# A change to a kernel

A Trainium2 kernel in raw Bass. Each change is traced through the code before it is run; then its result is given, and at the end why.

## The inputs

From the reference program:

~~~python
D_MODEL = 1024
BATCH = 1
SEQ = 256
DEPTH = 1
CHUNK = 64
MIX_WIDTH = D_MODEL
CONV_WIDTH = MIX_WIDTH // 2
CONV_KSIZE = 31
RW_WIDTH = MIX_WIDTH - CONV_WIDTH
RW_HEAD_DIM = 64
RW_HEADS = RW_WIDTH // RW_HEAD_DIM
LORA_W = 64
LORA_A = 64
LORA_G = 128
RW_PROJ = 3 * RW_WIDTH + LORA_W + LORA_A + LORA_G
IN_PROJ = 2 * CONV_WIDTH + RW_PROJ
PEER_HEADS = 8
PEER_NKEYS = 128
PEER_TOPK = 16
PEER_QDIM = 256
PEER_N_EXPERTS = PEER_NKEYS * PEER_NKEYS
PEER_TOKEN_BLOCK = 128
ALPHA = (2.0 * DEPTH) ** 0.25
BETA = (8.0 * DEPTH) ** -0.25
LN_EPS = 1e-5
GN_EPS = 64e-5
MEM_LEN = 256
HEAD_DIM = 64
EPS = 1e-6
CONV_CH = D_MODEL // 4
MOBA_WIDTH = D_MODEL // 2
N_MOBA_HEADS = MOBA_WIDTH // HEAD_DIM
GLA_WIDTH = D_MODEL // 4
N_GLA_HEADS = 4
GLA_DV = GLA_WIDTH // N_GLA_HEADS
GLA_DK = GLA_DV // 2
GLA_KEY_WIDTH = N_GLA_HEADS * GLA_DK
GLA_GATE_RANK = 16
GLA_GATE_NORMALIZER = 16.0
GLA_CHUNK = 64
MOBA_BLOCK = 256
MOBA_TOPK = 3
MOBA_QCHUNK = 32
CONV_K = 3
N_XATTN_HEADS = 4
def setup_inputs(seed=0):
    out = dict(first_inputs(seed))
    for name, value in second_inputs(seed + 1).items():
        if name != "x":
            out[name + "_2"] = value
    return out
def setup_inputs(seed=0):
    import zlib
    import numpy as np
    out = dict(_drawn_inputs(seed))
    spreads = {}
    factors = {'cond_b': 3.762,
     'conv_b': 6.8,
     'conv_ln_g': 8.0,
     'conv_ln_b': 8.0,
     'rw_w2': 8.0,
     'rw_a0': 8.0,
     'rw_kk': 8.0,
     'rw_ka': 7.241,
     'rw_rk': 3.635,
     'rw_lnx_g': 8.0,
     'rw_lnx_b': 8.0,
     'sc_conv_b_2': 6.086,
     'gla_b_gate_2': 8.0,
     'gla_norm_g_2': 3.992,
     'norm_xattn_g_2': 8.0,
     'norm_mem_g_2': 7.272,
     'ffn_conv_b_2': 23.459,
     'norm_ffn_g_2': 8.0}
    for name, (base, spread) in spreads.items():
        noise = np.random.default_rng([zlib.crc32(name.encode()), seed]).standard_normal(out[name].shape)
        drawn = base * np.exp(spread * noise) if base else spread * noise
        out[name] = __import__('jax').numpy.asarray(drawn.astype(out[name].dtype))
    for name, factor in factors.items():
        out[name] = (out[name] * factor).astype(out[name].dtype)
    return out
~~~

## The kernel

This version passes the check below. Parts that the changes do not touch are left out, as marked.

~~~python
from contextlib import ExitStack
import math
import concourse.bass as bass
from concourse import mybir
F32 = mybir.dt.float32
U32 = mybir.dt.uint32
F32R = mybir.dt.float32r
ALU = mybir.AluOpType
ACT = mybir.ActivationFunctionType
AX = mybir.AxisListType.X
P = 128
SEQ = 256
# ... lines 13 to 15 left out
CHUNK = 64
# ... lines 17 to 21 left out
NHEAD = 8
HD = 64
NKEYS = 128
PEER_H = 8
TOPK = 16
ALPHA = 2.0 ** 0.25
DECAY_SCALE = math.exp(-0.5)
LN_EPS, GN_EPS, RMS_EPS = 1e-5, 64e-5, 1e-6
LOWEST = -3.0e38
FF = 2752
FF_PAIRS = -(-FF // P)
PROJ = ("gqk", "v1", "q0", "ch", "q1", "k0", "k1", "v0", "gv", "go", "cc", "cb")
SLOTS = 4
SLOT = 4096
BANKS = 8
PARAM_LOADS = 37
LAST = SEQ // P * PEER_H - 1
V_ON_DVE = 4
WARM = 5
RW_ORDER = (6, 2, 3, 0, 1, 4, 5)
SPLIT_IN = (("in_conv", 3), ("in_conv", 0), ("in_conv", 1), ("in_rw", 6), ("in_rw", 2), ("in_rw", 3))
MOD_ORDER = (2, 0, 3, 1, 4, 5, 6, 7, 8, 9, 10, 11)
MOD_BESIDE = {2: 4, 4: 5, 8: 6, 16: 7}
LEVELS = (2, 4, 8, 16, 32)
TAPS_BESIDE = {2: 2, 4: 3, 8: 3}
PAIR_HEADS = ((0, 2), (1, 3), (4, 6), (5, 7))
PLACE = {h: 2 * p + i for p, two in enumerate(PAIR_HEADS) for i, h in enumerate(two)}
# ... lines 49 to 54 stand in the diff
    return [(("mod", b), "dve" if b < 4 else "act")]
JOBS = [(("c_T",), "act")]
for _b in (2, 0):
    JOBS += part_jobs(_b) + modulation_jobs(_b)
JOBS += part_jobs(3)
JOBS += [(("x_T", t, 0), "act") for t in range(NT)]
JOBS += modulation_jobs(3) + part_jobs(1) + modulation_jobs(1) + [(("x_T", t, 1), "act") for t in range(NT)]
JOBS += [(("in_conv", 2), "act"), (("params",), "act")] + [(("in_conv", i), "dve" if i < 2 else "act") for i in (3, 0, 1)]
JOBS += [(("in_rw", i), "dve") for i in RW_ORDER[:2]]
JOBS += [((n, i), "act") for n in ("lora_w", "lora_a") for i in range(2)]
JOBS += [(("in_rw", 3), "dve")] + [(("lora_g", i), "act") for i in range(2)]
JOBS += [(("in_rw", 0), "dve"), (("kk_sq",), "act"), (("in_rw", 1), "dve")] + [(("kk_n", j), "dve") for j in range(NPAIR)]
JOBS += [(("in_rw", i), "dve") for i in (4, 5)]
JOBS += [(("rw_T", n, t), "act") for n in ("kkd", "kend", "bend") for t in range(NT)]
JOBS += [(("pair", 0, p), "dve") for p in range(len(PAIR_HEADS))]
JOBS += [(("bonus", i), "dve") for i in range(2)] + [(("rw_T", "v", t), "act") for t in range(NT)]
JOBS += [(("pair", 1, p), "dve") for p in range(len(PAIR_HEADS))]
for _t in range(NT):
    JOBS += [(("mv", _t), "act"), (("inv_T", _t), "act"), (("inv_move", _t), "act")]
# ... lines 74 to 98 left out
JOBS += [(("query", 4), "act"), (("query", 5), "act"), (("scores", 4), "act")]
JOBS += [(("query", 6), "act"), (("scores", 5), "act"), (("query", 7), "act"), (("scores", 6), "act"), (("scores", 7), "act")]
# ... lines 101 to 129 left out
def assign_banks():
    bank_of, before = {}, {}
    job_in, kept, turn = [None] * BANKS, set(), 0
    for job, _ in JOBS:
# ... lines 134 to 145 left out
        if job in bank_of:
            kept.remove(bank_of[job])
            continue
        ahead = BEGINS_AHEAD.get(job, [])
        for j in ahead + [job]:
# ... lines 151 to 157 left out
            if j in ahead:
                kept.add(b)
# ... lines 160 to 172 left out
for _tile in RAW_TILES:
    RAW_AT.append((COLS, sum(n for _, n in _tile)))
# ... lines 175 to 177 left out
def weight_blocks():
    blocks = [(("cond", 2), 0, ("modp", 2)), (("cond", 0), 1, ("modp", 0)), (("cond", 3), 2, ("modp", 3)),
# ... lines 180 to 186 left out
              (("held", "keys"), 2, ("scores", 7)), (("wq", 0), 1, ("query", 1, 1)),
# ... lines 188 to 198 left out
def block_kernel(nc, A, out):
    ctx = ExitStack()
    with ctx:
        sems, counts = {}, {}
        def sem(name):
            if name not in sems:
                sems[name] = ctx.enter_context(nc.semaphore(name))
            return sems[name]
# ... lines 207 to 210 left out
        emptied = {"act": sem("emptied_by_act"), "dve": sem("emptied_by_dve"), "dots": sem("u_free"), "conv": sem("conv_ready")}
# ... lines 212 to 217 left out
        for t in range(NT):
            turn["h2_P", t] = ("dots", (t + 1) * PEER_H * TOPK)
# ... lines 220 to 226 left out
        def was_emptied(eng, *name):
            by, n = turn[name]
            eng.wait_ge(emptied[by], n)
# ... lines 230 to 248 left out
        iota = sb("iota", [P, TOPK])
# ... lines 250 to 255 left out
        st = sb("st", [P, 64])
# ... lines 257 to 261 left out
        arena = sb("arena", [P, ARENA])
# ... lines 263 to 309 left out
        chunk_decay = st[:, 32:48].rearrange("p (a b) -> p a b", b=NCH)
# ... lines 311 to 316 left out
        keysT = ring[:, 2, 0:2 * PEER_H * P].rearrange("p (a b) -> p a b", b=P)
        q_of = ring[:, 2, 2 * PEER_H * P:2 * PEER_H * P + 4 * SEQ].rearrange("p (a b c) -> p a b c", a=2, b=2)
        memx = ring[:, 2, 0:NT * D].rearrange("p (a b) -> p a b", b=D)
        memT = ring[:, 2, NT * D:].rearrange("p (a b) -> p a b", b=SEQ)
        s12 = at(0, NT * PEER_H + 1, 2 * NKEYS)
# ... lines 322 to 326 left out
        TK = 23808
        tk = at(TK, 2, NKEYS)
        cand = at(TK + 256, TOPK, TOPK)
        hit = at(TK + 512, 2, TOPK, TOPK)
        SM = 22784
        best = at(SM, 2, TOPK)
        best_i = at(SM + 32, 2 * TOPK).bitcast(U32).rearrange("p (a b) -> p a b", b=TOPK)
        best_f = at(SM + 64, 2, TOPK)
        sc = at(SM + 96, TOPK)
        sc_i = at(SM + 112, TOPK).bitcast(U32)
        half_i = at(SM + 128, 2 * TOPK).bitcast(U32).rearrange("p (a b) -> p a b", b=TOPK)
        half_f = at(SM + 160, 2, TOPK)
        picked = at(SM + 192, 2, TOPK)
        gate_e = at(SM + 224, TOPK)
# ... lines 341 to 344 left out
        stage = at(SM + 864, 2 * TOPK).bitcast(U32).rearrange("p (a b) -> p a b", b=TOPK)
        experts = at(SM + 304, (NT * PEER_H + 1) * TOPK).bitcast(U32)
        gates = at(SM + 592, (NT * PEER_H + 1) * TOPK)
# ... lines 348 to 377 left out
        top, total = at(28128, NHEAD, NT), at(28144, NHEAD, NT)
# ... lines 379 to 435 left out
        for name, s, _ in BLOCKS:
# ... lines 437 to 451 left out
        def loaded(eng, *name):
            s, n, _ = place[name]
# ... lines 454 to 468 left out
        def _(sp):
# ... lines 470 to 472 left out
            for name, s, free_after in BLOCKS:
# ... lines 474 to 481 left out
                if name == ("w_lr",):
                    sp.wait_ge(sem("v_in_7"), 2 * NT * PEER_H * 16)
# ... lines 484 to 490 left out
        def _(pool):
# ... lines 492 to 516 left out
            for e in range(2):
                h = slice(HD * e, HD * e + HD)
# ... lines 519 to 534 left out
            for e in range(2):
                own = slice(CHUNK * e, CHUNK * e + CHUNK)
# ... lines 537 to 545 left out
            for i, back in enumerate((0, -P, 0)):
                v = alibi[:, i * P:(i + 1) * P]
                step(g.iota(v, pattern=[[1, P]], base=back, channel_multiplier=-1, allow_small_or_imprecise_dtypes=True))
# ... lines 549 to 551 left out
            step(g.iota(iota[:, :], pattern=[[1, TOPK]], base=0, channel_multiplier=0, allow_small_or_imprecise_dtypes=True))
# ... lines 553 to 558 left out
            def add_taps(n):
                for k in range(tap["k"], tap["k"] + n):
                    pool.wait_ge(sem("tap_ready"), k)
                    signal(g.tensor_tensor(conv[:, 2:4, :], conv[:, 2:4, :], taps(k), ALU.add), sem("taps_added"))
# ... lines 563 to 565 left out
            for i, b in enumerate(LEVELS):
                for t in range(NT):
# ... lines 568 to 571 left out
                    signal(g.tensor_tensor(off_t[:, i % 2, t, :, :], pairs[:, t, :, 0, :],
                                           level[:, i + 1, :].unsqueeze(1).to_broadcast([P, NHEAD, CHUNK]), ALU.mult),
# ... lines 574 to 576 left out
            def copy_rows(n):
                pool.wait_ge(sem("experts_ready"), n + 1)
                g.tensor_copy(stage[:, n % 2, :], experts[:, n * TOPK:(n + 1) * TOPK]).then_inc(sem("staged"), 1)
            def gather(n):
                pool.wait_ge(sem("staged"), n + 1)
                for r in range(2):
                    left = (2 * n + r - 1) * 8
                    for j in range(8):
# ... lines 585 to 587 left out
                        g.indirect_dma_start(u_rows[:, j, :], None, A["peer_u"], bass.IndirectOffsetOnAxis(ap=row, axis=0)
                                             ).then_inc(sem(f"u_in_{j}"), 16)
                    for j in range(8):
# ... lines 591 to 593 left out
                        g.indirect_dma_start(v_rows[:, j, :], None, A["peer_v"], bass.IndirectOffsetOnAxis(ap=row, axis=0)
                                             ).then_inc(sem(f"v_in_{j}"), 16)
                        if (r, j) == (1, 3) and n < LAST:
                            copy_rows(n + 1)
            copy_rows(0)
            for n in range(LAST + 1):
                gather(n)
        @block.tensor
        def _(pe):
# ... lines 603 to 671 left out
            def split_in(kind, i):
# ... lines 673 to 676 left out
                for e in range(2):
                    f = slice(e * P, (e + 1) * P)
# ... lines 679 to 741 left out
            low_rank("lora_w", slice(0, 64), 0, 12)
            low_rank("lora_a", slice(64, P), 0, 12)
            in_rw(3)
            low_rank("lora_g", slice(0, P), 512, 13)
# ... lines 746 to 753 left out
            for j in range(NPAIR):
                b, rows = begin("kk_n", j), slice(32 * j, 32 * j + 32)
# ... lines 756 to 761 left out
            half_of = lambda n: slice(CHUNK * n, CHUNK * n + CHUNK)
# ... lines 763 to 854 left out
            def state_in(*chunks):
                banks = {c: begin("psi", c) for c in chunks}
                for h in range(NHEAD):
                    out_ = half_of(h % 2), slice(HD * (h // 2), HD * (h // 2) + HD)
                    ch = slice(h * HD, (h + 1) * HD)
# ... lines 860 to 921 left out
            for t in range(NT):
# ... lines 923 to 926 left out
                for c in range(max(2 * t, 1), 2 * t + 2):
                    src = psi[:, 0, :, :] if c == 1 else state[:, c - 2, :, :]
                    half = CHUNK * (c % 2)
# ... lines 930 to 976 left out
            def scores(h, *t):
# ... lines 978 to 1151 left out
            for j in range(NPAIR):
                b = begin("att_o", j)
                for e in range(2):
                    i, ch = 2 * j + e, slice(HD * e, HD * e + HD)
                    was_emptied(pe, "att_T", i)
                    vh = slice(HD * i, HD * i + HD)
# ... lines 1158 to 1162 left out
            def mixed_out(t, i, between=None):
                lo = low("w_out_2", i).rearrange("p (k n) -> p k n", n=512)
                pe.wait_ge(sem(f"out2_split_{i}"), 1)
                b, tok = (early if between else begin)("out2", t, i), slice(t * P, (t + 1) * P)
                for k in (2, 3, 4, 5, 6, 7, 0, 1):
# ... lines 1168 to 1171 left out
                    elif k == 0:
                        pe.wait_ge(sem("y2_split"), 2)
                        if between:
                            between()
# ... lines 1176 to 1187 left out
            def mem_scores(t):
                was_emptied(pe, "xq", t)
                two = [begin("xs", t, e) for e in range(2)]
                for j in range(2):
                    for e in range(2):
                        ch = slice(HD * e, HD * e + HD)
# ... lines 1194 to 1248 left out
            def down(kt, t, i):
                n = min(P, FF - kt * P)
                w = low("down", kt // 4)[0:n, (kt % 4) * D:(kt % 4 + 1) * D]
                tok, half = slice(t * P, (t + 1) * P), slice(i * 512, i * 512 + 512)
                return products(acc[t, i], (hi_ff[0:n, kt, tok], lo_ff[0:n, kt, tok]), (hi_down[0:n, down_part(kt), half], w[:, half]),
# ... lines 1254 to 1268 left out
        def _(act):
# ... lines 1270 to 1283 left out
            def std(t, e, scale=1.0):
                n_std["n"] += 1
                act.wait_ge(sem("var_ready"), n_std["n"])
                signal(fn(st[:, 4 + t:5 + t], st[:, 2 * t + 1:2 * t + 2], ACT.Sqrt, bias=eps[:, e:e + 1], scale=scale),
# ... lines 1288 to 1292 left out
            for e, tile in enumerate(RAW_TILES):
                at_ = 0
                for name, n in tile:
# ... lines 1296 to 1306 left out
                    else:
                        flat = A[name]
                        while len(flat.shape) > 1:
                            flat = flat.rearrange("a b -> (a b)") if len(flat.shape) == 2 else flat.rearrange("a b c -> (a b) c")
                        loads.setdefault(e, []).append((raw[at_:at_ + n, e, :], flat.rearrange("(a b) -> a b", b=P)))
# ... lines 1312 to 1328 left out
            for i in range(2):
                for t in range(NT):
                    k, tok = slice(4 * i, 4 * i + 4), slice(t * P, (t + 1) * P)
# ... lines 1332 to 1485 left out
            def query(h, *t):
                tok, n = (slice(t[0] * P, t[0] * P + P), P) if t else (slice(0, SEQ), SEQ)
                if h >= 2:
                    computed(act, "scores", h - 2, *(t if h < 6 and t else (NT - 1,) if h < 6 else ()))
# ... lines 1490 to 1492 left out
            def scores(h, *t):
                if t:
                    computed(act, "scores", h, *t)
                    empty(fn(s12[:, h + PEER_H * t[0], :], bank("scores", h, *t)[:, 0:2 * NKEYS], ACT.Copy), "scores", h, *t)
                else:
                    take(s12[:, h:h + PEER_H + 1:PEER_H, :], "scores", h)
            def soft(heads):
                act.wait_ge(sem("best_ready"), heads)
                fn(gate_e, sc, ACT.Exp, bias=st[:, 50:51], accum_out=st[:, 51:52]).then_inc(sem("soft_ready"), 1)
            def gate_diagonals(n, r):
                act.wait_ge(sem("gates_ready"), n + 1)
                act.nop(nofuse=True)
                act.drain()
                for j in range(8):
                    fn(gate_diag[:, j, :], ident[:, :], ACT.Copy, scale=gates[:, bass.ds(n * TOPK + (8 * r + j), 1)])
            def activate(n, between=None):
                for r in range(2):
                    act.wait_ge(sem("u_free"), n * 16 + 8 * (r + 1))
                    fn(gz[:, r, :], z[:, r, :], ACT.Gelu).then_inc(sem("gelu_ready"), 1)
                    act.drain()
                    if not isinstance(n, int) or n * 2 + r > 1:
                        act.wait_ge(sem("v_free"), n * 16 + 8 * (r - 1))
                    first = V_ON_DVE if isinstance(n, int) and (n, r) == (LAST, 1) else 0
# ... lines 1516 to 1519 left out
                    if not (isinstance(n, int) and n == LAST):
# ... lines 1521 to 1525 left out
                    if between:
                        between(r)
            def queries_beside_0(r):
                query(4 + r)
                if r:
                    scores(4)
            def queries_beside_1(r):
                if r == 0:
                    query(6)
                    scores(5)
                    query(7)
                    scores(6)
                    scores(7)
            input_T(0)
            std(1, 0)
            for what, h in FIRST_SCORES:
                query(h, 0) if what == "query" else scores(h, 0)
                if (what, h) == ("query", 1):
                    soft(1)
                elif (what, h) == ("scores", 1):
                    std(1, 0)
            input_T(1)
            for what, h in FIRST_SCORES:
                query(h, 1) if what == "query" else scores(h, 1)
# ... lines 1550 to 1570 left out
            for t in range(NT):
                if t:
                    for tm in range(NT):
                        std(tm, 2, 1.0 / D)
                    activate(t * PEER_H, memory)
                with act.Fori(2 if t == 0 else t * PEER_H + 1, PEER_H if t == 0 else LAST) as n:
                    activate(n)
            activate(LAST)
# ... lines 1579 to 1590 left out
            def high_h(name, t):
                for i in range(2):
                    k, tok = slice(4 * i, 4 * i + 4), slice(t * P, (t + 1) * P)
# ... lines 1594 to 1629 left out
            for h in range(NHEAD):
                for t in range(NT):
                    p = sc2[:, h, 0:P] if t == 0 else sc2[:, h, P:3 * P]
                    ins = fn(p, p, ACT.Exp, bias=top[:, h, t:t + 1], accum_out=total[:, h, t:t + 1])
# ... lines 1634 to 1643 left out
            def mixed_high(n):
                act.wait_ge(sem("mix2_ready"), n)
                k = (slice(6, 8), slice(0, 2))[n - 1]
# ... lines 1647 to 1675 left out
            def mem_exp(t):
                act.wait_ge(sem("xs_max_ready"), t + 1)
                for e in range(2):
                    for j in range(2):
                        h = 2 * j + e
                        ins = fn(xs[:, h, t, :], bank("xs", t, e)[:, j * SEQ:(j + 1) * SEQ], ACT.Exp, bias=top[:, h, t:t + 1],
# ... lines 1682 to 1752 left out
        def _(dve):
# ... lines 1754 to 1761 left out
            def rstd(t):
                n_std["n"] += 1
                dve.wait_ge(sem("std_ready"), n_std["n"])
                step(v.reciprocal(st[:, 6 + t:7 + t], st[:, 4 + t:5 + t]))
# ... lines 1766 to 1771 left out
            def statistics(src, t, i):
                bn = st[:, 8 + 12 * t:20 + 12 * t].rearrange("p (a b) -> p a b", b=6)
                step(v.bn_stats(bn[:, i, :], src[:, i * 512:(i + 1) * 512]))
            def mean_and_variance(t):
                signal(v.bn_aggr(st[:, 2 * t:2 * t + 2], st[:, 8 + 12 * t:20 + 12 * t]), sem("var_ready"))
            def centred(dst, src, t):
                return v.tensor_scalar(dst, src, st[:, 2 * t:2 * t + 1], st[:, 6 + t:7 + t], ALU.subtract, ALU.mult)
            def mean_square(junk, src, t):
                signal(v.scalar_tensor_tensor(out=junk, in0=src, scalar=1.0, in1=src, op0=ALU.mult, op1=ALU.mult,
                                              accum_out=st[:, 2 * t + 1:2 * t + 2]), sem("var_ready"))
            def mod_bias(i):
# ... lines 1783 to 1786 left out
                empty(v.scalar_tensor_tensor(out=mod_sum, in0=cond_b, scalar=ident[:, i:i + 1], in1=bank("modp", i), op0=ALU.mult,
                                             op1=ALU.add), "modp", i)
# ... lines 1789 to 1798 left out
            for i in range(2):
                half = slice(i * 512, i * 512 + 512)
                computed(dve, "mod", 2 + i)
                for t in range(NT):
                    ins = v.scalar_tensor_tensor(out=xn[:, t, half], in0=bank("mod", 2 + i), scalar=1.0, in1=xn[:, t, half],
                                                 op0=ALU.add, op1=ALU.mult)
# ... lines 1805 to 1808 left out
                for t in range(NT):
                    ins = v.tensor_tensor(xn[:, t, half], xn[:, t, half], bank("mod", i), ALU.add)
# ... lines 1811 to 1813 left out
            for n, (i, t) in enumerate((i, t) for i in range(2) for t in range(NT)):
                k, tok = slice(4 * i, 4 * i + 4), slice(t * P, (t + 1) * P)
                dve.wait_ge(sem("h1_high"), n + 1)
                signal(v.tensor_tensor(lo_h1[:, k, tok], hT[:, k, tok], hi_h1[:, k, tok], ALU.subtract), sem("h1_split"))
            def in_low(p):
                (w, _), (dst, _) = in_columns(slot, *SPLIT_IN[p]), in_columns(low, *SPLIT_IN[p])
# ... lines 1820 to 1824 left out
            step(v.tensor_scalar(keep_ka[:, :], col[:, COL["rw_ka"]:COL["rw_ka"] + 4], -1.0, 1.0, ALU.mult, ALU.add))
            signal(v.tensor_scalar(keep_mu[:, :], col[:, COL["mu_shift"]:COL["mu_shift"] + 14], -1.0, 1.0, ALU.mult, ALU.add),
# ... lines 1827 to 1833 left out
            def shift(i):
                dve.wait_ge(sem("shift_kept"), RW_ORDER.index(i) + 1)
                for e in range(2):
                    f = 2 * i + e
                    ins = v.scalar_tensor_tensor(out=rw[:, f, 1:SEQ], in0=bank("in_rw", i)[:, e * SEQ:e * SEQ + SEQ - 1],
                                                 scalar=col_of("mu_shift", f), in1=rw[:, f, 1:SEQ], op0=ALU.mult, op1=ALU.add)
# ... lines 1840 to 1843 left out
            def convolve(n):
                for k in range(tap["n"], min(tap["n"] + n, CONV_K)):
                    settled()
                    for j in (0, 1):
                        u, w = u_pad[:, j, k:k + SEQ], col_of("conv_w", 4 * k + j)
                        if k == 0:
                            ins = v.tensor_scalar(conv_acc[:, j, :], u, w, col_of("conv_b", j), ALU.mult, ALU.add)
                        else:
                            dst = conv if k == CONV_K - 1 else conv_acc
                            ins = v.scalar_tensor_tensor(out=dst[:, j, :], in0=u, scalar=w, in1=conv_acc[:, j, :], op0=ALU.mult, op1=ALU.add)
# ... lines 1854 to 1857 left out
            decay_b = st[:, 32:48].unsqueeze(2).to_broadcast([P, NPAIR * NCH, CHUNK])
# ... lines 1859 to 1865 left out
            for j in range(NPAIR):
                step(v.tensor_tensor_scan(cum[:, j, :], restart[:, :], sig_w[:, j, :], 0.0, ALU.mult, ALU.add))
# ... lines 1868 to 1870 left out
            for j in range(NPAIR):
                step(v.tensor_scalar(kend[:, j, :], rate_a[:, j, :], col_of("rw_ka", j), keep_ka[:, j:j + 1], ALU.mult, ALU.add))
# ... lines 1873 to 1909 left out
            heads = lambda m: m.unsqueeze(1).to_broadcast([P, NHEAD, CHUNK])
            mask = earlier_c.rearrange("p a b -> p (a b)").unsqueeze(1).to_broadcast([P, 4, P])
            for t in range(NT):
# ... lines 1913 to 1925 left out
                signal(v.tensor_tensor(invT[:, t, :, :], invT[:, t, :, :], heads(ident_c), ALU.add), sem("inv_start"))
            was_emptied(dve, "rw_T", "bend", 1)
            for c in (1, 2):
                step(v.tensor_tensor(phi[:, c - 1, :, :], ident_c.unsqueeze(1).to_broadcast([P, NPAIR, HD]),
                                     chunk_decay[:, :, c:c + 1].to_broadcast([P, NPAIR, HD]), ALU.mult))
            convolve(3)
            mod_bias(MOD_BESIDE[2])
            for blk in LEVELS:
                for t in range(NT):
                    for name, m in (("inv_n", inv), ("inv_t", invT)):
                        if name == "inv_n" and blk == 32:
                            continue
# ... lines 1938 to 1940 left out
                        empty(v.tensor_tensor(part, part, more, ALU.add), name, t, blk)
# ... lines 1942 to 1945 left out
            def add_change(c):
                computed(dve, "phi", c)
                empty(v.tensor_tensor(phi[:, c - 1, :, :], phi[:, c - 1, :, :],
                                      bank("phi", c)[:, 0:NPAIR * HD].rearrange("p (a b) -> p a b", b=HD), ALU.add), "phi", c)
            def add_read(t):
                for e in range(2):
                    computed(dve, "rdw", t, e)
                    empty(v.tensor_tensor(rdw[:, t, :, e * CHUNK:(e + 1) * CHUNK],
                                          bank("rdw", t, e)[:, 0:NPAIR * CHUNK].rearrange("p (a b) -> p a b", b=CHUNK),
                                          kr[:, :, t, 1, e * CHUNK:(e + 1) * CHUNK], ALU.add), "rdw", t, e)
            def add_state(c):
                computed(dve, "state", c)
                was_emptied(dve, "psi", c)
                empty(v.tensor_tensor(state[:, c - 1, :, :], bank("state", c)[:, 0:NPAIR * HD].rearrange("p (a b) -> p a b", b=HD),
                                      psi[:, c, :, :], ALU.add), "state", c)
# ... lines 1961 to 1967 left out
            empty(v.tensor_tensor(conv, conv, bank("conv_mean")[:, 0:SEQ].unsqueeze(1).to_broadcast([P, 4, SEQ]), ALU.subtract),
                  "conv_mean")
            for t in range(NT):
                computed(dve, "y_state", t)
                was_emptied(dve, "y_local", t, 1)
                s = slice(0 if t else CHUNK, P)
                y = y_rw[:, :, t * P:(t + 1) * P][:, :, s]
                empty(v.tensor_tensor(y, y, bank("y_state", t).rearrange("p (a b) -> p a b", b=P)[:, :, s], ALU.add), "y_state", t)
# ... lines 1976 to 1984 left out
            signal(v.tensor_tensor(conv, conv, conv_r.unsqueeze(1).to_broadcast([P, 4, SEQ]), ALU.mult), sem("conv_n_ready"))
# ... lines 1986 to 1992 left out
            for j in range(NPAIR):
                step(v.tensor_scalar(y_rw[:, j, :], y_rw[:, j, :], col_of("rw_lnx_g", j), col_of("rw_lnx_b", j), ALU.mult, ALU.add))
            settled()
            step(v.tensor_tensor(y_rw, y_rw, k_, ALU.add))
# ... lines 1997 to 2000 left out
            def norm(dst, src, t, gain, shift_, stats=True):
# ... lines 2002 to 2006 left out
                step(v.scalar_tensor_tensor(out=dst, in0=src, scalar=st[:, 2 * t:2 * t + 1], in1=gain, op0=ALU.subtract, op1=ALU.mult))
                rstd(t)
                return v.scalar_tensor_tensor(out=dst, in0=dst, scalar=st[:, 6 + t:7 + t], in1=shift_, op0=ALU.mult, op1=ALU.add)
            def add_gated(name, gate, t, alpha=ALPHA):
                for i in range(2):
                    half = slice(i * 512, i * 512 + 512)
                    computed(dve, name, t, i)
                    empty(v.tensor_tensor(h2[:, t, half], bank(name, t, i), gate[:, half], ALU.mult), name, t, i)
                    settled()
                    step(v.scalar_tensor_tensor(out=x[:, t, half], in0=x[:, t, half], scalar=alpha, in1=h2[:, t, half], op0=ALU.mult,
                                                op1=ALU.add))
                    settled()
                    statistics(x[:, t, :], t, i)
                settled()
            dve.wait_ge(sem("rows_in"), 32)
            was_emptied(dve, "mod", 11)
            for t in range(NT):
                add_gated("out1", gate1, t)
                step(norm(x[:, t, :], x[:, t, :], t, ln1_g, ln1_b, stats=False))
# ... lines 2026 to 2127 stand in the diff
                if between:
                    between()
                rstd(t)
                signal(v.tensor_scalar(r_diag[t][:, :], ident[:, :], st[:, 6 + t:7 + t], None, ALU.mult), sem("mix_T_ready"))
            def lr_low():
                dve.wait_ge(sem("proj_high"), 1)
                w, dst = (m("w_lr")[:, 0:KD * 16].rearrange("p (k n) -> p k n", n=16) for m in (slot, low))
                signal(v.tensor_tensor(dst, w, hi_lr[:, :, :], ALU.subtract), sem("proj_split"))
            normed_input(0)
            dve.wait_ge(sem("gelu_ready"), 2 * LAST + 2)
            step(v.tensor_tensor(aw, gz[:, 1, :], gates[:, LAST * TOPK + 8:LAST * TOPK + 16], ALU.mult))
            settled()
            for j in range(V_ON_DVE):
                dve.wait_ge(sem(f"v_in_{j}"), LAST * 32 + 32)
                if j == 0:
                    step(v.tensor_scalar(y_dve, v_rows[:, j, :], aw[:, j:j + 1], None, ALU.mult))
                else:
                    step(v.scalar_tensor_tensor(out=y_dve, in0=v_rows[:, j, :], scalar=aw[:, j:j + 1], in1=y_dve, op0=ALU.mult,
                                                op1=ALU.add))
# ... lines 2147 to 2149 left out
            step(v.scalar_tensor_tensor(out=x[:, 1, :], in0=x[:, 1, :], scalar=ALPHA, in1=y_dve, op0=ALU.mult, op1=ALU.add))
            settled()
            after_peer(1, 1.0)
# ... lines 2153 to 2156 left out
            def scaled(name, t):
                rms(t)
                signal(v.tensor_scalar(r_diag[t][:, :], ident[:, :], st[:, 6 + t:7 + t], None, ALU.mult), sem(name + "_ready"))
            def gained(name, gain, t):
                for i in range(2):
                    computed(dve, name, t, i)
                    g = col[:, COL[gain] + 4 * i:COL[gain] + 4 * i + 4].unsqueeze(2).to_broadcast([P, 4, P])
                    empty(v.tensor_tensor(hT[:, 4 * i:4 * i + 4, t * P:(t + 1) * P],
                                          bank(name, t, i).rearrange("p (a b) -> p a b", b=P), g, ALU.mult), name, t, i)
            def residual(name, t, *halves):
                for i in halves or range(2):
                    half = slice(i * 512, i * 512 + 512)
                    computed(dve, name, t, i)
                    empty(v.tensor_tensor(x[:, t, half], x[:, t, half], bank(name, t, i), ALU.add), name, t, i)
                settled()
            n_h = {"n": 0}
            def low_h(t):
                for i in range(2):
                    k, tok = slice(4 * i, 4 * i + 4), slice(t * P, (t + 1) * P)
# ... lines 2176 to 2178 left out
            def proj_low(p):
                (w, _), (dst, _) = proj_columns(slot, PROJ[p]), proj_columns(low, PROJ[p])
# ... lines 2181 to 2193 left out
            empty(v.tensor_scalar(g_b, bank("gate")[:, 0:SEQ], col_of("gla_b_gate_2", 0), None, ALU.add), "gate")
# ... lines 2195 to 2200 left out
            signal(v.tensor_tensor_scan(g_l, restart[:, :], g_b, 0.0, ALU.mult, ALU.add), sem("gate_cum_ready"))
# ... lines 2202 to 2208 left out
            g_end = chunks(g_e)[:, :, CHUNK - 1:CHUNK].to_broadcast([P, NCH, CHUNK])
            signal(v.tensor_tensor(chunks(kend2), chunks(kdd), g_end, ALU.mult), sem("gla_in_ready"))
            proj_low(5)
            for h in range(4):
                computed(dve, "gla", h)
                empty(v.tensor_tensor(g_at[:, h, :, :], bank("gla", h)[:, 0:SEQ].rearrange("p (a b) -> p a b", a=NT),
                                      earlier[:, 1, :].unsqueeze(1).to_broadcast([P, NT, P]), ALU.mult), "gla", h)
            for p in (6, 7, 8):
                proj_low(p)
            for h in range(NHEAD):
                computed(dve, "att", h)
                empty(v.scalar_tensor_tensor(out=sc2[:, h, :], in0=alibi[:, :], scalar=2.0 ** (-8.0 * (h + 1) / NHEAD),
                                             in1=bank("att", h)[:, 0:3 * P], op0=ALU.mult, op1=ALU.add), "att", h)
            settled()
            step(v.tensor_reduce(top[:, :, 0], sc2[:, :, 0:P], AX, ALU.max, negate=True))
            signal(v.tensor_reduce(top[:, :, 1], sc2[:, :, P:3 * P], AX, ALU.max, negate=True), sem("att_max_ready"))
# ... lines 2225 to 2229 left out
            step(v.tensor_tensor(sc2[:, :, 0:P], sc2[:, :, 0:P], total[:, :, 0:1].to_broadcast([P, NHEAD, P]), ALU.mult))
            signal(v.tensor_tensor(sc2[:, :, P:3 * P], sc2[:, :, P:3 * P], total[:, :, 1:2].to_broadcast([P, NHEAD, 2 * P]), ALU.mult),
                   sem("att_p_ready"))
            for c in range(NCH - 1):
# ... lines 2234 to 2236 left out
                if c == 0:
                    signal(v.memset(st[:, 60:61], 0.0), sem("gla_state_ready"))
                else:
                    e = (c + 1) * CHUNK - 1
                    signal(v.scalar_tensor_tensor(out=g_s[:, c, :], in0=g_s[:, c - 1, :], scalar=g_e[:, e:e + 1], in1=g_u,
                                                  op0=ALU.mult, op1=ALU.add), sem("gla_state_ready"))
# ... lines 2243 to 2249 left out
            for k in range(3):
                for j in range(2):
                    w = col_of("sc_conv_w_2", 2 * k + j)
                    if k == 0:
                        step(v.tensor_scalar(ch2[:, j, :], cpad[:, j, 0:SEQ], w, col_of("sc_conv_b_2", j), ALU.mult, ALU.add))
                    else:
                        step(v.scalar_tensor_tensor(out=ch2[:, j, :], in0=cpad[:, j, k:k + SEQ], scalar=w, in1=ch2[:, j, :],
                                                    op0=ALU.mult, op1=ALU.add))
# ... lines 2258 to 2262 left out
            def mixed_low(n):
                dve.wait_ge(sem("y2_high"), n)
                k = (slice(6, 8), slice(0, 2))[n - 1]
# ... lines 2266 to 2282 left out
            def mem_max(t):
                for e in range(2):
                    computed(dve, "xs", t, e)
                    ins = v.tensor_reduce(top[:, e:4:2, t], bank("xs", t, e).rearrange("p (a b) -> p a b", a=2), AX, ALU.max, negate=True)
                    step(ins) if e == 0 else signal(ins, sem("xs_max_ready"))
            def mem_weights(t):
# ... lines 2289 to 2291 left out
                signal(v.tensor_tensor(xs[:, :, t, :], xs[:, :, t, :], total[:, 0:4, t:t + 1].to_broadcast([P, 4, SEQ]), ALU.mult),
# ... lines 2293 to 2330 left out
            for i in range(FF_PAIRS):
                n = min(P, FF - i * P)
                dve.wait_ge(sem("ff_tap_ready"), 2 * i + 2)
                for back in (1, 2):
                    for g, name in enumerate(("ffn_a", "ffn_g")):
                        c = COL[name] + (3 - back) * FF_PAIRS + i
                        u = ff_u[0:n, i % 4, g, back:SEQ]
                        ins = v.scalar_tensor_tensor(out=u, in0=bank("up", i)[0:n, g * SEQ:(g + 1) * SEQ - back], scalar=col[0:n, c:c + 1],
                                                     in1=u, op0=ALU.mult, op1=ALU.add)
# ... lines 2340 to 2361 left out
            for t in range(NT):
                residual("down", t)
                rms(t, fin)
                signal(v.scalar_tensor_tensor(out=fin[:, t, :], in0=x[:, t, :], scalar=st[:, 6 + t:7 + t], in1=fin_g, op0=ALU.mult,
# ... lines 2366 to 2386 left out
~~~

## The check

Each version is built for the chip and then run in the instruction-level simulator with its race detector on. The run must end, and the outputs must be finite and agree with the reference within bounds. A version can fail by a data race, a semaphore race, a deadlock, NaN or inf, wrong values, a read of memory that it has not written, or a refusal by the build. The simulator fills memory that was never written with NaN and refuses most reads of bytes that still belong to an earlier tile.

## Change 1, to the kernel above

~~~diff
--- before.py
+++ after.py
@@ -49,6 +49,7 @@
 CROSSED = 4
 IN_TWO_BANKS = ("inv_w", "inv_n")
 FIRST_SCORES = (("query", 0), ("scores", 0), ("query", 1), ("query", 2), ("scores", 1), ("query", 3), ("scores", 2), ("scores", 3))
+PICK_STEPS = 17
 def part_jobs(b):
     return [(("modp", b), "dve")]
 def modulation_jobs(b):
@@ -2026,102 +2027,135 @@
                 settled()
                 if t == 0:
                     signal(norm(h2[:, t, :], x[:, t, :], t, scale2, shift2), sem("h2_ready"))
-            def pick(m):
-                v.tensor_copy(tk.rearrange("p a b -> p (a b)"), s12[:, bass.ds(m, 1), :].rearrange("p a b -> p (a b)"))
-                v.drain()
+            flat = cand.rearrange("p a b -> p (a b)")
+            def pick_scores(m):
+                def chosen(k):
+                    dve.wait_ge(sem("picked"), m * PICK_STEPS + k)
+                v.tensor_copy(tk.rearrange("p a b -> p (a b)"), s12[:, bass.ds(m, 1), :].rearrange("p a b -> p (a b)")
+                              ).then_inc(sem("picked"), 1)
+                yield
                 for top in range(2):
                     e = slice(8 * top, 8 * top + 8)
-                    for half in range(2):
-                        v.max(best[:, half, e], tk[:, half, :])
-                    v.drain()
-                    for half in range(2):
-                        v.max_index(best_i[:, half, e], best[:, half, e], tk[:, half, :])
+                    chosen(3 * top + 1)
+                    v.max(best[:, 0, e], tk[:, 0, :])
+                    v.max(best[:, 1, e], tk[:, 1, :]).then_inc(sem("picked"), 1)
+                    yield
+                    chosen(3 * top + 2)
+                    v.max_index(best_i[:, 0, e], best[:, 0, e], tk[:, 0, :])
+                    v.max_index(best_i[:, 1, e], best[:, 1, e], tk[:, 1, :]).then_inc(sem("picked"), 1)
+                    yield
                     if top == 0:
-                        v.drain()
-                        for half in range(2):
-                            v.match_replace(tk[:, half, :], best[:, half, e], tk[:, half, :], LOWEST)
-                        v.drain()
-                v.drain()
+                        chosen(3)
+                        v.match_replace(tk[:, 0, :], best[:, 0, e], tk[:, 0, :], LOWEST)
+                        v.match_replace(tk[:, 1, :], best[:, 1, e], tk[:, 1, :], LOWEST).then_inc(sem("picked"), 1)
+                        yield
+                chosen(6)
                 v.tensor_tensor(cand, best[:, 0, :].unsqueeze(2).to_broadcast([P, TOPK, TOPK]),
                                 best[:, 1, :].unsqueeze(1).to_broadcast([P, TOPK, TOPK]), ALU.add)
-                v.tensor_copy(best_f, best_i)
-                v.drain()
-                flat = cand.rearrange("p a b -> p (a b)")
-                for top in range(2):
-                    e = slice(8 * top, 8 * top + 8)
-                    v.max(sc[:, e], flat)
-                    v.drain()
-                    v.max_index(sc_i[:, e], sc[:, e], flat)
-                    if top == 0:
-                        v.tensor_scalar(st[:, 50:51], sc[:, 0:1], -1.0, None, ALU.mult)
-                        v.drain()
-                        v.match_replace(flat, sc[:, e], flat, LOWEST)
-                        v.drain()
-                v.drain()
+                v.tensor_copy(best_f, best_i).then_inc(sem("picked"), 1)
+                yield
+                chosen(7)
+                v.max(sc[:, 0:8], flat).then_inc(sem("picked"), 1)
+                yield
+                chosen(8)
+                v.tensor_scalar(st[:, 50:51], sc[:, 0:1], -1.0, None, ALU.mult)
+                v.max_index(sc_i[:, 0:8], sc[:, 0:8], flat).then_inc(sem("picked"), 1)
+                yield
+            def pick_experts(m):
+                def chosen(k):
+                    dve.wait_ge(sem("picked"), m * PICK_STEPS + k)
+                chosen(9)
+                v.match_replace(flat, sc[:, 0:8], flat, LOWEST).then_inc(sem("picked"), 1)
+                yield
+                chosen(10)
+                v.max(sc[:, 8:16], flat).then_inc(sem("picked"), 1)
+                yield
+                chosen(11)
+                v.max_index(sc_i[:, 8:16], sc[:, 8:16], flat).then_inc(sem("picked"), 1)
+                yield
+                chosen(12)
                 v.tensor_scalar(half_i[:, 0, :], sc_i, 4, None, ALU.logical_shift_right).then_inc(sem("best_ready"), 1)
-                v.tensor_scalar(half_i[:, 1, :], sc_i, TOPK - 1, None, ALU.bitwise_and)
-                v.drain()
-                v.tensor_copy(half_f, half_i)
-                v.drain()
+                v.tensor_scalar(half_i[:, 1, :], sc_i, TOPK - 1, None, ALU.bitwise_and).then_inc(sem("picked"), 1)
+                yield
+                chosen(13)
+                v.tensor_copy(half_f, half_i).then_inc(sem("picked"), 1)
+                yield
+                chosen(14)
                 v.tensor_tensor(hit, half_f.unsqueeze(3).to_broadcast([P, 2, TOPK, TOPK]),
-                                iota[:, :].unsqueeze(1).unsqueeze(1).to_broadcast([P, 2, TOPK, TOPK]), ALU.is_equal)
-                v.drain()
-                v.tensor_tensor(hit, hit, best_f.unsqueeze(2).to_broadcast([P, 2, TOPK, TOPK]), ALU.mult)
-                v.drain()
-                v.tensor_reduce(picked, hit, AX, ALU.add)
-                v.drain()
+                                iota[:, :].unsqueeze(1).unsqueeze(1).to_broadcast([P, 2, TOPK, TOPK]), ALU.is_equal
+                                ).then_inc(sem("picked"), 1)
+                yield
+                chosen(15)
+                v.tensor_tensor(hit, hit, best_f.unsqueeze(2).to_broadcast([P, 2, TOPK, TOPK]), ALU.mult).then_inc(sem("picked"), 1)
+                yield
+                chosen(16)
+                v.tensor_reduce(picked, hit, AX, ALU.add).then_inc(sem("picked"), 1)
+                yield
+                chosen(17)
                 v.scalar_tensor_tensor(out=experts[:, bass.ds(m * TOPK, TOPK)], in0=picked[:, 0, :], scalar=float(NKEYS),
                                        in1=picked[:, 1, :], op0=ALU.mult, op1=ALU.add).then_inc(sem("experts_ready"), 1)
+                yield
+            def finish(steps):
+                for _ in steps:
+                    pass
             def weigh_head(m):
                 dve.wait_ge(sem("soft_ready"), m + 1)
                 v.reciprocal(st[:, 51:52], st[:, 51:52])
                 v.drain()
                 v.tensor_scalar(gates[:, bass.ds(m * TOPK, TOPK)], gate_e, st[:, 51:52], None, ALU.mult
                                 ).then_inc(sem("gates_ready"), 1)
-            def dots(n, t, between=None, after=None):
+            def dots(n, t, beside=(None, None), after=None):
                 if isinstance(n, int) and n % PEER_H == 0:
                     dve.wait_ge(sem("h2_placed"), t + 1)
                 for r in range(2):
                     if not (isinstance(n, int) and n == 0):
                         dve.wait_ge(sem("gelu_ready"), n * 2 + (r - 1))
                     for j in range(8):
+                        if beside[r]:
+                            next(beside[r])
                         dve.wait_ge(sem(f"u_in_{j}"), n * 32 + 16 * (r + 1))
                         ins = v.scalar_tensor_tensor(out=u_rows[:, j, :], in0=u_rows[:, j, :], scalar=1.0, in1=h2_banks[t],
                                                      op0=ALU.mult, op1=ALU.mult, accum_out=z[:, r, j:j + 1])
                         ins.then_inc(sem("u_free"), 1)
+                    if beside[r]:
+                        finish(beside[r])
                     if isinstance(n, int) and n == LAST:
                         continue
                     if r == 0:
-                        if between:
-                            between()
-                        pick(n + 1)
+                        if isinstance(n, int) and n == 0:
+                            finish(pick_experts(1))
+                            was_emptied(dve, "scores", 2, 0)
                         if after:
                             after()
                     else:
                         weigh_head(n + 1)
             was_emptied(dve, "scores", 0, 0)
-            pick(0)
+            finish(pick_scores(0))
+            finish(pick_experts(0))
             weigh_head(0)
             signal(norm(h2[:, 1, :], x[:, 1, :], 1, scale2, shift2), sem("h2_ready"))
-            dots(0, 0, lambda: was_emptied(dve, "scores", 1, 0))
-            dots(1, 0, lambda: was_emptied(dve, "scores", 2, 0))
+            was_emptied(dve, "scores", 1, 0)
+            dots(0, 0, (pick_scores(1), pick_scores(2)))
+            was_emptied(dve, "scores", 3, 0)
+            dots(1, 0, (pick_experts(2), pick_scores(3)))
             was_emptied(dve, "scores", 7)
             def after_peer(t, alpha=ALPHA):
                 dve.wait_ge(sem("rows2_in"), 32)
                 add_gated("y2", gate2, t, alpha)
                 step(norm(x[:, t, :], x[:, t, :], t, ln2_g, ln2_b, stats=False))
                 settled()
-            with dve.Fori(2, PEER_H) as n:
-                dots(n, 0)
+            for n in range(2, PEER_H):
+                dots(n, 0, (pick_experts(n + 1), pick_scores(n + 2)))
             loaded(dve, "mem")
             for t in range(NT):
                 mean_square(ring[:, 2, (NT + t) * D:(NT + t + 1) * D], memx[:, t, :], t)
             for t in range(NT):
                 rstd(t)
                 signal(v.tensor_scalar(memx[:, t, :], memx[:, t, :], st[:, 6 + t:7 + t], None, ALU.mult), sem("memn_ready"))
-            dots(PEER_H, 1, after=lambda: after_peer(0))
-            with dve.Fori(PEER_H + 1, LAST) as n:
-                dots(n, 1)
+            dots(PEER_H, 1, (pick_experts(PEER_H + 1), pick_scores(PEER_H + 2)), lambda: after_peer(0))
+            for n in range(PEER_H + 1, LAST - 1):
+                dots(n, 1, (pick_experts(n + 1), pick_scores(n + 2)))
+            dots(LAST - 1, 1, (pick_experts(LAST), None))
             dots(LAST, 1)
             def normed_input(t, between=None):
                 mean_square(xn1[:, t, :], x[:, t, :], t)
~~~

### Trace

1. The diff, hunk by hunk.
 - Constant `PICK_STEPS = 17` is added.
 - `pick(m)` with drains becomes two generators, `pick_scores` and `pick_experts`. They wait on and increment a new semaphore `picked`, and touch `tk`, `best`, `best_i`, `best_f`, `cand`, `sc`, `sc_i`, `st[:, 50:51]`, `half_i`, `half_f`, `hit`, `picked`, `experts`.
 - `finish` exhausts a generator.
 - `dots` takes `beside` and calls `next(beside[r])` before each of the 8 dot products of each r; `pick(n + 1)` after r=0 goes. At n=0 it finishes `pick_experts(1)` and waits for `("scores", 2, 0)`.
 - The calls change: head 1's emptied wait moves ahead of `dots(0)`, head 3's is added ahead of `dots(1)`.
 - Both `dve.Fori` loops become Python loops, and `LAST - 1` is peeled.

2. Do the counts of `picked` add up? For head m, relative to 17m: copy 1; top=0 waits 1, 2, 3 and makes 2, 3, 4; top=1 waits `3 * top + 1` = 4, then 5, making 5 and 6; `chosen(6)` makes 7; 7 makes 8; 8 makes 9. In `pick_experts`, waits 9 to 16 make 10 to 17, and `chosen(17)` guards the write of `experts`. The total is 17, equal to the constant, so head m+1 starts at 17(m+1). Every increment and wait is on the vector engine, in program order, so no other increment can meet these waits.

3. Can `next` run off a generator's end? `pick_scores` yields 1+3+2+1+1+1 = 9 times; `pick_experts` yields 9 times. Eight `next` calls leave one part for `finish`. `beside[r]` is `None` in `dots(LAST, 1)` and at r=1 of `LAST - 1`, and both uses are guarded.

4. Does the sequence of heads hold? `dots(0)`: scores(1), experts(1), scores(2). `dots(1)`: experts(2), scores(3). Middle trip n=5: experts(6), scores(7). n=7: experts(8), scores(9). n=8: experts(9), scores(10). n=13: experts(14), scores(15). n=14: experts(15). Heads 0 to 15 each get both parts, alternating. The `s12` reads are covered by emptied waits for heads 0, 1, 2 and 3, then `was_emptied(dve, "scores", 7)` ahead of n=2.

5. Are same-engine hazards closed without the drains? The Trainium skill states that VectorE is strict FIFO but that its pipeline flush does not make a same-engine read after write safe, while a semaphore does. Each dependent stage waits for the previous stage's increment. Where a stage has two instructions, the increment sits on the second, behind the first in the FIFO. `best_f` made at count 7 is read after count 15; `st[:, 50:51]`, written before the count-9 instruction, is behind `chosen(9)`. Within the vector engine the values are ordered.

6. Could `picked` deadlock? Each wait asks for an increment issued earlier on its own engine. The emptied waits for heads 2 (moved forward) and 3 (new) name scores in `FIRST_SCORES`, which the scalar engine evacuates in its printed loop ahead of `activate`. Nothing there needs a later vector result except `soft(1)`, met by `finish(pick_experts(0))`.

7. Does another engine use the selection buffers? Yes: `soft(heads)` waits `best_ready >= heads`, then runs `fn(gate_e, sc, ACT.Exp, bias=st[:, 50:51], accum_out=st[:, 51:52])` and increments `soft_ready`. So the scalar engine reads `sc` and `st[:, 50:51]`. The forward edge is intact: `best_ready` rides on the instruction after `chosen(12)`, when all of `sc` is written.

8. Is the reverse edge intact, from that read to the next overwrite of `sc`? Before the change, `pick(n + 1)` ran after r=0, and `weigh_head(n + 1)` ended r=1 with `dve.wait_ge(sem("soft_ready"), m + 1)`. Only in the next trip did `pick(n + 2)` write `sc`. That wait came between every read by `soft` and the next write.

9. Now run `dots(0)`. At r=0 head 1's scores are selected, then `finish(pick_experts(1))` raises `best_ready` to 2, releasing `soft(2)`. At r=1 `pick_scores(2)` runs: j=0 copy, j=1 max, j=2 index, j=3 replace, j=4 max, j=5 index, j=6 `cand`, j=7 `v.max(sc[:, 0:8], flat)`; `finish` then writes `st[:, 50:51]`. Only afterwards comes `weigh_head(1)`, with its wait for `soft_ready >= 2`. The overwrite precedes the wait that says the reader has finished.

10. Does some other wait order it? At n=0 the `gelu_ready` wait is skipped by `if not (isinstance(n, int) and n == 0)`. `was_emptied(dve, "scores", 2, 0)` reports an evacuation in the `FIRST_SCORES` loop, where only `soft(1)` is called. The `u_in_j` waits at 16 and 32 report gathers; `copy_rows` and `gather` depend on `experts_ready`, `staged` and buffer-free counts, not on the softmax of head 1. The `picked` waits are local. No printed edge remains.

11. Does it repeat in the steady state? At n=5, `pick_experts(6)` raises `best_ready` to 7 during r=0. At r=1 the wait is `gelu_ready >= 10`, the total after `activate(4)`. `pick_scores(7)` writes `sc` at j=7, ahead of `weigh_head(6)`, which waits for 7 of `soft_ready`. The call of `soft` for later heads lies in left-out lines; wherever it sits, it cannot start before `best_ready` reaches its count, and `soft_ready` is the completion signal the vector engine uses. On trip 0 no printed wait substitutes for it.

12. Are `gate_e` and `st[:, 51:52]` also exposed? Neither is written by the generators, and `weigh_head` still waits before reading them. `experts` has a separate column range per head, and `hit` and `best_f` stay on the vector engine. The unrolled loops keep the same dot and gate counts.

13. Weighing: counts, yields, head order and operands hold. The fault is the lost edge from the scalar engine's read of `sc` and `st[:, 50:51]` to the vector engine's writes for the next head, first in `dots(0)` at r=1. Timing may often let `soft` finish early, but nothing orders the pair, so the race detector should report it before any wrong gates matter.

Verdict before the run: it fails with a data race (chance of passing: 6 in 100).

### Result

The version failed with a data race.

~~~text
RaceCondition: Single-core race (core 0)
WRITE(arena) without proper synchronization with prior op READ(arena) which is Activation instruction #260, but this WRITE is only synchronized with Activation instructions through #223.
Prior Instruction I-7976 : ACT Activation wait:S[best_ready]>=2 out=[dt.float32@arena_set+23008:[[28160, 128], [1, 16]], dt.float32@st_set+51:[[64, 128], [1, 1]]] in=[dt.float32@arena_set+22880:[[28160, 128], [1, 16]], dt.float32@st_set+50:[[64, 128], [1, 1]], 1, 0] func=ActivationFunctionType.Exp  update:S[soft_ready]++1
Current Instruction I-9593 : DVE Max wait:S[picked]>=41 out=[dt.float32@arena_set+22880:[[28160, 128], [1, 8]]] in=[dt.float32@arena_set+24064:[[28160, 128], [1, 256]]]  update:S[picked]++1
~~~

## Trying a fix

Step 9 found this: wait picked>=41 is 2 * 17 + 7, the `v.max(sc[:, 0:8], flat)` of `pick_scores(2)`, and Activation #260 is `soft(2)`, waiting best_ready>=2. The repair puts both late steps behind `weigh_head`, whose `soft_ready` wait already sits after all dots.

~~~diff
--- before.py
+++ after.py
@@ -2112,5 +2112,5 @@
                         dve.wait_ge(sem("gelu_ready"), n * 2 + (r - 1))
                     for j in range(8):
-                        if beside[r]:
+                        if beside[r] and (r, j) != (1, 7):
                             next(beside[r])
                         dve.wait_ge(sem(f"u_in_{j}"), n * 32 + 16 * (r + 1))
@@ -2118,5 +2118,5 @@
                                                      op0=ALU.mult, op1=ALU.mult, accum_out=z[:, r, j:j + 1])
                         ins.then_inc(sem("u_free"), 1)
-                    if beside[r]:
+                    if beside[r] and r == 0:
                         finish(beside[r])
                     if isinstance(n, int) and n == LAST:
@@ -2130,4 +2130,6 @@
                     else:
                         weigh_head(n + 1)
+                        if beside[r]:
+                            finish(beside[r])
             was_emptied(dve, "scores", 0, 0)
             finish(pick_scores(0))
~~~

At r=1 seven `next` calls stop after `cand`; both remaining parts, which write `sc` and `st[:, 50:51]`, follow the `soft_ready` wait on every trip. That wait keeps its place after the eighth dot, so it asks nothing new of the left-out `soft` calls and adds no deadlock. Counts of `picked` stay 17 per head. A second fault hidden behind the first is the main remaining risk, and a moderate one. Chance of passing: 88 in 100.

The patched version passed the check.

The run confirms that the added order cures the fault; the patched version was not run on a chip. `weigh_head(n + 1)` now precedes both parts that write `sc` and `st[:, 50:51]`. Given up is the eighth part's place beside the last dot product; the ninth already followed the dots. A `soft_ready` wait directly before `v.max(sc[:, 0:8], flat)` was the other place, but its freedom from deadlock depends on left-out `soft` calls.

## Why change 1 failed

The rule: when one engine overwrites scratch that another engine reads, the write must be ordered after that read, by a semaphore wait or a chain of them that shows the read is done. It comes from the code and the message. The Trainium skill (architecture overview) calls engines independent and unsynchronized access to one memory a real hazard, so a chip could compute wrong gates; not run. Before the change, `weigh_head(n + 1)` ended each trip ahead of `pick(n + 2)`.

The trace in hindsight. The forecast before the first run was right, and by the real cause. Step 9 decided it.

Step 6 is false in "Nothing there needs a later vector result except `soft(1)`": the same loop runs `std(1, 0)` after `("scores", 1)`, which waits on `var_ready`, a vector-engine signal. Likely `norm(h2[:, 1, :], ...)`, issued before `dots(0)`, supplies it, so no deadlock follows; the patched version passed.

Step 10's remark on the gathers' buffer-free counts, and step 11's on later `soft` calls, rested partly on left-out lines. The message settles the doubt for trip 0: no edge reaches `soft(2)`. Later trips were not reported; the patched version orders them in the same way.

To carry over. When the selection for the next head is moved forward to run beside other work, check that the wait for the other engine's last read of the shared scratch, here `soft_ready` for `sc`, still comes before the first new write; a semaphore private to the writing engine does not replace it.
